# A change to a kernel

A Trainium2 kernel in Tile. Each change is traced through the code before it is run; then its result is given, and at the end why.

## The inputs

From the reference program:

~~~python
D_MODEL = 1024
BATCH = 1
SEQ = 512
DEPTH = 2
CHUNK = 64
Q_BLOCK = 128
N_HEADS = 4
HEAD_DIM = 128
BRANCH_W = N_HEADS * HEAD_DIM
RET_DK = HEAD_DIM
RET_DV = HEAD_DIM
GLA_DK = HEAD_DIM // 2
GLA_DV = HEAD_DIM
GLA_LOWRANK = 16
GLA_TAU = 16.0
FOX_D = HEAD_DIM
N_BRANCH = 3
D_FF = 2816
CONV_W = 3
ROPE_BASE = 10000.0
EPS = 1e-6
IN_SPLITS = (
    N_HEADS * RET_DK, N_HEADS * RET_DK, N_HEADS * RET_DV, N_HEADS * RET_DV,
    N_HEADS * GLA_DK, N_HEADS * GLA_DK, N_HEADS * GLA_DV, GLA_LOWRANK, N_HEADS * GLA_DV,
    N_HEADS * FOX_D, N_HEADS * FOX_D, N_HEADS * FOX_D, N_HEADS,
)
IN_W = sum(IN_SPLITS)
kernel_name = 'hybrid_ret_gla_fox_adaln_convffn'
F32 = jnp.float32
_drawn_inputs = setup_inputs
def setup_inputs(seed: int = 0) -> dict:
    key = jax.random.key(seed)
    ks = jax.random.split(key, 24)
    def nrm(k, shape, scale):
        return jax.random.normal(k, shape, F32) * scale
    L, D = DEPTH, D_MODEL
    return {
        'x': nrm(ks[0], (BATCH, SEQ, D), 1.0),
        'c': nrm(ks[1], (BATCH, D), 1.0),
        'norm1_g': 1.0 + nrm(ks[2], (L, D), 0.02),
        'norm2_g': 1.0 + nrm(ks[3], (L, D), 0.02),
        'w_ada': nrm(ks[4], (L, D, 6 * D), 0.5 * D ** -0.5),
        'b_ada': nrm(ks[5], (L, 6 * D), 0.02),
        'w_in': nrm(ks[6], (L, D, IN_W), D ** -0.5),
        'w_gla_a2': nrm(ks[7], (L, GLA_LOWRANK, N_HEADS * GLA_DK), GLA_LOWRANK ** -0.5),
        'b_gla_a': nrm(ks[8], (L, N_HEADS * GLA_DK), 0.1),
        'b_fox_f': 1.0 + nrm(ks[9], (L, N_HEADS), 0.1),
        'ret_norm_g': 1.0 + nrm(ks[10], (L, N_HEADS * RET_DV), 0.02),
        'gla_norm_g': 1.0 + nrm(ks[11], (L, GLA_DV), 0.02),
        'q_norm_g': 1.0 + nrm(ks[12], (L, FOX_D), 0.02),
        'k_norm_g': 1.0 + nrm(ks[13], (L, FOX_D), 0.02),
        'w_br': nrm(ks[14], (L, N_BRANCH, BRANCH_W, D), BRANCH_W ** -0.5),
        'w_mg': nrm(ks[15], (L, D, N_BRANCH * D), D ** -0.5),
        'b_mg': nrm(ks[16], (L, N_BRANCH * D), 0.02),
        'w_o': nrm(ks[17], (L, D, D), D ** -0.5),
        'w_up': nrm(ks[18], (L, D, 2 * D_FF), D ** -0.5),
        'w_conv': nrm(ks[19], (L, CONV_W, D_FF), CONV_W ** -0.5),
        'b_conv': nrm(ks[20], (L, D_FF), 0.02),
        'w_down': nrm(ks[21], (L, D_FF, D), D_FF ** -0.5),
    }
def setup_inputs(seed=0):
    import zlib
    import numpy as np
    out = dict(_drawn_inputs(seed))
    spreads = {}
    factors = {'norm1_g': 5.813,
     'norm2_g': 6.748,
     'b_gla_a': 7.698,
     'b_fox_f': 8.0,
     'ret_norm_g': 8.0,
     'gla_norm_g': 8.0,
     'q_norm_g': 8.0,
     'k_norm_g': 8.0,
     'b_mg': 8.0,
     'b_conv': 8.0}
    for name, (base, spread) in spreads.items():
        noise = np.random.default_rng([zlib.crc32(name.encode()), seed]).standard_normal(out[name].shape)
        drawn = base * np.exp(spread * noise) if base else spread * noise
        out[name] = jnp.asarray(drawn.astype(out[name].dtype))
    for name, factor in factors.items():
        out[name] = (out[name] * factor).astype(out[name].dtype)
    return out
~~~

## The kernel

This version passes the check below.

~~~python
from contextlib import ExitStack
import concourse.bass as bass
import concourse.tile as tile
from concourse import mybir
from concourse._compat import with_exitstack
F32 = mybir.dt.float32
F32R = mybir.dt.float32r
BF16 = mybir.dt.bfloat16
AF = mybir.ActivationFunctionType
ALU = mybir.AluOpType
AX = mybir.AxisListType
E_ = ("e", 0)
P0 = ("p", 0)
P1 = ("p", 1)
P2 = ("p", 2)
L = 2
GB0 = 8
NA = 3
D = 1024
S = 512
NH = 4
HD = 128
DFF = 2816
KD = D // 128
KFF = DFF // 128
NB = S // 128
EPS = 1e-6
GKW = 276
UW = 1024
PC = {}
_o = 0
for _n, _w in (("g1", 8), ("g2", 8), ("bada", 48), ("bmg", 24), ("cw0", 22), ("cw1", 22), ("cw2", 22),
               ("cb", 22), ("retg", 4), ("glag", 1), ("qg", 1), ("kg", 1), ("foxb", 1)):
    PC[_n] = (_o, _w)
    _o += _w
NP = _o
CC = {}
_o = 0
for _n, _w in (("ident", 128), ("suf", 128), ("mask", 128), ("ind", 2),
               ("eps", 1), ("heps", 1), ("one", 1), ("mhalf", 1)):
    CC[_n] = (_o, _w)
    _o += _w
NC = _o
@with_exitstack
def tile_hybrid_layers(ctx: ExitStack, tc: tile.TileContext, xT, cvec, wall, wada, par, a2, cst, tabs, out):
    nc = tc.nc
    PS = bass.MemoryType.PSUM
    const = ctx.enter_context(tc.tile_pool(name="const", bufs=1))
    slots = ctx.enter_context(tc.tile_pool(name="slots", bufs=NSLOT))
    wr_p = ctx.enter_context(tc.tile_pool(name="wr", bufs=4))
    wh_p = ctx.enter_context(tc.tile_pool(name="wh", bufs=4))
    wl_p = ctx.enter_context(tc.tile_pool(name="wl", bufs=4))
    sm_p = ctx.enter_context(tc.tile_pool(name="sm", bufs=2))
    psm = ctx.enter_context(tc.tile_pool(name="psm", bufs=8 - NA, space=PS))
    psa = ctx.enter_context(tc.tile_pool(name="psa", bufs=NA, space=PS))
    V, A, G, T, Q = nc.vector, nc.scalar, nc.gpsimd, nc.tensor, nc.sync
    def slot(nm, dt=F32):
        return slots.tile([128, S], dt, tag="slot", name=nm)
    def bm(nm="bm"):
        return psm.tile([128, S], F32, tag="m", name=nm)
    live = [0]
    def free(n=1):
        live[0] -= n
    def ba(nm="ba"):
        live[0] += 1
        return psa.tile([128, S], F32, tag="a", name=nm)
    C = const.tile([128, NC], F32, tag="cst", name="cst")
    def cc(n):
        o, w = CC[n]
        return C[:, o:o + w]
    P_l = [const.tile([128, NP], F32, tag=f"par{l}", name=f"par{l}") for l in range(L)]
    def pp(l, n, i=0, w=1):
        o, _ = PC[n]
        return P_l[l][:, o + i:o + i + w]
    mod = [const.tile([128, 48], F32, tag=f"mod{l}", name=f"mod{l}") for l in range(L)]
    der = [const.tile([128, 32], F32, tag=f"der{l}", name=f"der{l}") for l in range(L)]
    a2t = [const.tile([21, 256], F32, tag=f"a2{l}", name=f"a2{l}") for l in range(L)]
    cact = const.tile([128, D], F32, tag="cact", name="cact")
    crow = const.tile([1, D], F32, tag="crow", name="crow")
    ones = const.tile([128, 128], F32, tag="ones", name="ones")
    warm = const.tile([128, S], BF16, tag="warm", name="warm")
    x = [const.tile([128, S], F32, tag=f"x{k}", name=f"x{k}") for k in range(KD)]
    state = {"prep": 0, "dma": 0}
    raw, wgt = {}, {}
    NU = wall.shape[0]
    def dma_to(u):
        while state["dma"] < min(u, NU):
            i = state["dma"]
            raw[i] = wr_p.tile([128, UW], F32, tag="wr", name="wr")
            Q.dma_start(out=raw[i], in_=wall[i])
            state["dma"] += 1
    def prep_to(u):
        while state["prep"] < min(u, NU):
            i = state["prep"]
            dma_to(i + 1)
            hi = wh_p.tile([128, UW], F32R, tag="wh", name="wh")
            lo = wl_p.tile([128, UW], F32R, tag="wl", name="wl")
            r = raw.pop(i)
            A.copy(hi, r)
            V.tensor_tensor(lo, r, hi.bitcast(F32), op=ALU.subtract)
            wgt[i] = (hi, lo)
            state["prep"] += 1
    ada0 = {}
    ada_jobs = []
    ada_raw = []
    def ada_dma():
        if ada_jobs and not ada_raw:
            l, b, post = ada_jobs.pop(0)
            r = wr_p.tile([128, D], F32, tag="wr", name="ar")
            Q.dma_start(out=r, in_=wada[l * 48 + b])
            ada_raw.append((l, b, post, r))
    def ada_sum(l, b, r):
        V.scalar_tensor_tensor(out=r, in0=r, scalar=1.0, in1=cact, op0=ALU.mult, op1=ALU.mult,
                               accum_out=mod[l][:, b:b + 1])
    def ada_step():
        if ada_raw:
            l, b, post, r = ada_raw.pop(0)
            ada_sum(l, b, r)
            if post:
                post()
        ada_dma()
    def ada_need(l, sec):
        while any(j[:2] <= (l, sec * 8 + 7) for j in ada_raw + ada_jobs):
            ada_step()
    def ada_fin(l, sec, k0, k1):
        m = mod[l][:, sec * 8 + k0:sec * 8 + k1]
        b = pp(l, "bada", sec * 8 + k0, k1 - k0)
        if sec in (1, 4):
            V.scalar_tensor_tensor(out=m, in0=m, scalar=1.0, in1=b, op0=ALU.add, op1=ALU.add)
            V.tensor_tensor(m, m, pp(l, "g1" if sec == 1 else "g2", k0, k1 - k0), op=ALU.mult)
        else:
            V.tensor_tensor(m, m, b, op=ALU.add)
    for l in range(L):
        for sec in ((0, 1, 2, 3, 4, 5) if l else (2, 3, 4, 5)):
            for b in range(8):
                ada_jobs.append((l, sec * 8 + b, (lambda l=l, sec=sec: ada_fin(l, sec, 0, 8)) if b == 7 else None))
    def setup_layer(l):
        Q.dma_start(out=P_l[l], in_=par[l])
        Q.dma_start(out=a2t[l], in_=a2[l])
    def derive(l):
        d = der[l]
        V.tensor_scalar(d[:, 0:24], pp(l, "bmg", 0, 24), 0.5, None, op0=ALU.mult)
        V.tensor_scalar(d[:, 24:28], pp(l, "retg", 0, 4), 0.5, None, op0=ALU.mult)
        V.tensor_scalar(d[:, 28:29], pp(l, "glag"), 0.5, None, op0=ALU.mult)
        V.tensor_scalar(d[:, 29:30], pp(l, "qg"), float(HD) ** -0.5, None, op0=ALU.mult)
    pend = []
    active = []
    queue = []
    def flush():
        while pend:
            pend.pop(0)()
    def advance(kind):
        for g in list(active):
            t = g[1]
            if g[2] or t[0] != kind:
                continue
            if kind == "p" and live[0] + t[1] > NA:
                return
            if len(t) > 2 and not all(t[2]()):
                return
            g[2] = True
            g[1] = next(g[0], None)
            if g[1] is None:
                active.remove(g)
    def tick(n=1, fl=True):
        if fl:
            flush()
        for g in active:
            g[2] = False
        for _ in range(n):
            if queue and len(active) < 8 and tickcount[0] % rate[0] == 0:
                it = queue.pop(0)
                active.append([it, next(it), False])
        advance("e")
        advance("p")
        if ada_on[0] and tickcount[0] % 3 == 2:
            ada_step()
        tickcount[0] += 1
    tickcount = [0]
    rate = [1]
    ada_on = [True]
    def drain():
        flush()
        while active or queue:
            tick(1)
    def mm3(o, wh, wl, ah, al, first, last):
        T.matmul(o, lhsT=wh, rhs=ah, start=first, stop=False)
        T.matmul(o, lhsT=wh, rhs=al, start=False, stop=False)
        T.matmul(o, lhsT=wl, rhs=ah, start=False, stop=last)
    LA = 3
    cur = [0]
    hfree = {}
    def unit():
        u = cur[0]
        prep_to(u + 1)
        dma_to(u + LA)
        cur[0] += 1
        return wgt.pop(u)
    def ahead():
        prep_to(cur[0] + 2)
        dma_to(cur[0] + LA + 1)
    def col_block(act, evac, half=True, ticks=1):
        ahead()
        wh, wl = unit()
        o = bm()
        for kc in range(KD):
            sl = slice(kc * 128, kc * 128 + 128)
            mm3(o, wh[:, sl], wl[:, sl], act[kc][0], act[kc][1], kc == 0, kc == KD - 1)
            if kc == 3:
                tick(ticks)
        pend.append(lambda: evac(o))
        tick(ticks, False)
    HS = (slice(0, S // 2), slice(S // 2, S))
    FULL = slice(0, S)
    def square_acc(k, acc, ts=FULL):
        if k == 0:
            A.activation(acc[:, ts], x[k][:, ts], AF.Square)
        else:
            t = slot("sq")
            A.activation(t[:, ts], x[k][:, ts], AF.Square)
            V.tensor_tensor(acc[:, ts], acc[:, ts], t[:, ts], op=ALU.add)
    class Norm:
        def __init__(self, acc):
            self.acc = acc
            self.ps = bm("nrm")
            self.pb = bm("nrmb")
            self.rb = slot("rb")
            self.v = sm_p.tile([128, 4], F32, tag="v", name="v")
            self.r = sm_p.tile([128, 4], F32, tag="r", name="r")
        def sums(self, b0, b1):
            for b in range(b0, b1):
                T.matmul(self.ps[:, b:b + 1], lhsT=self.acc[:, b * 128:b * 128 + 128], rhs=ones[:, 0:1],
                         start=True, stop=True)
            v, r = self.v[:, b0:b1], self.r[:, b0:b1]
            V.tensor_scalar(v, self.ps[:, b0:b1], 1.0 / D, EPS, op0=ALU.mult, op1=ALU.add)
            G.tensor_tensor(r, v, cc("mhalf").to_broadcast([128, b1 - b0]), op=ALU.pow)
        def spread(self, b0, b1):
            for b in range(b0, b1):
                T.matmul(self.pb[:, b * 128:b * 128 + 128], lhsT=self.r[:, b:b + 1].to_broadcast([128, 128]),
                         rhs=cc("ident"), start=True, stop=True)
            ts = slice(b0 * 128, b1 * 128)
            A.copy(self.rb[:, ts], self.pb[:, ts])
    def h_alloc():
        return [(slot("hhi", F32R), slot("hlo", F32R)) for _ in range(KD)]
    def h_a(l, sec, k, rb, h, ts):
        Acol = mod[l][:, (sec + 1) * 8 + k:(sec + 1) * 8 + k + 1]
        Bcol = mod[l][:, sec * 8 + k:sec * 8 + k + 1]
        t = slot("ht")
        V.scalar_tensor_tensor(out=t[:, ts], in0=x[k][:, ts], scalar=Acol, in1=rb[:, ts], op0=ALU.mult, op1=ALU.mult)
        A.activation(h[k][0][:, ts], t[:, ts], AF.Identity, bias=Bcol)
        return t
    def h_b(l, sec, k, t, h, ts):
        Bcol = mod[l][:, sec * 8 + k:sec * 8 + k + 1]
        V.scalar_tensor_tensor(out=h[k][1][:, ts], in0=t[:, ts], scalar=Bcol, in1=h[k][0][:, ts].bitcast(F32),
                               op0=ALU.add, op1=ALU.subtract)
    def ada0_sums(kc):
        for i in range(2):
            part = sm_p.tile([128, 2], F32, tag="part", bufs=4, name="part")
            for q in range(2):
                r = ada0[kc, i, q]
                V.scalar_tensor_tensor(out=r, in0=r, scalar=1.0, in1=cact[:, q * S:q * S + S], op0=ALU.mult,
                                       op1=ALU.mult, accum_out=part[:, q:q + 1])
            m = mod[0][:, i * 8 + kc:i * 8 + kc + 1]
            G.tensor_tensor(m, part[:, 0:1], part[:, 1:2], op=ALU.add)
            G.tensor_tensor(m, m, pp(0, "bada", i * 8 + kc), op=ALU.add)
            if i:
                G.tensor_scalar(m, m, 1.0, None, op0=ALU.add)
                G.tensor_tensor(m, m, pp(0, "g1", kc), op=ALU.mult)
    def head_group(l, sec, nm, h, half):
        live[0] += NA
        GB = GB0 if not half else 6
        banks = [bm() for _ in range(GB - NA)] + [psa.tile([128, S], F32, tag="a", name="ga") for _ in range(NA)]
        got = {}
        def mms(kc, hf):
            ts = FULL if hf is None else HS[hf]
            for b in range(GB):
                f = kc * GB + b
                if f // 8 not in got:
                    ahead()
                    got[f // 8] = unit()
                wh, wl = got[f // 8]
                sl = slice((f % 8) * 128, (f % 8) * 128 + 128)
                o = banks[b][:, ts]
                st = kc == 0 and hf != 1
                sp = kc == KD - 1
                kw = {} if hf is None else {"skip_group_check": True}
                T.matmul(o, lhsT=wh[:, sl], rhs=h[kc][0][:, ts], start=st, stop=False, **kw)
                T.matmul(o, lhsT=wh[:, sl], rhs=h[kc][1][:, ts], start=False, stop=False, **kw)
                T.matmul(o, lhsT=wl[:, sl], rhs=h[kc][0][:, ts], start=False, stop=sp, **kw)
        if not half:
            ada0_sums(0)
            t = h_a(l, sec, 0, nm.rb, h, FULL)
            prep_to(1)
            ada0_sums(1)
            h_b(l, sec, 0, t, h, FULL)
            for kc in range(KD):
                if kc + 1 < KD:
                    t = h_a(l, sec, kc + 1, nm.rb, h, FULL)
                    if kc + 2 < KD:
                        ada0_sums(kc + 2)
                    h_b(l, sec, kc + 1, t, h, FULL)
                mms(kc, None)
        else:
            hq = [(1, 0), (2, 0), (3, 0), (0, 1), (1, 1)]
            for kc in range(2, KD):
                hq += [(kc + 2, 0)] * (kc + 2 < KD) + [(kc, 1)]
            hp = []
            def hc(n=1):
                for _ in range(n):
                    if hq:
                        kc, hf = hq.pop(0)
                        hp.append((kc, hf, h_a(l, sec, kc, nm.rb, h, HS[hf])))
                    if hp and (len(hp) > 1 or not hq):
                        kc, hf, t = hp.pop(0)
                        h_b(l, sec, kc, t, h, HS[hf])
            hc(2)
            mms(0, 0)
            nm.sums(2, 4)
            hc()
            mms(1, 0)
            nm.spread(2, 4)
            hc(2)
            mms(2, 0)
            for kc in range(KD):
                hc()
                mms(kc, 1)
                hc()
                if kc + 3 < KD:
                    mms(kc + 3, 0)
        return banks
    def tail_blocks(js, n, wof, act, upd, sq, acc, nxt):
        flush()
        os = {j: bm() for j in js}
        todo = {0: [], 1: []}
        for hf in (0, 1):
            for j in js:
                for kc in range(n):
                    def f(hf=hf, j=j, kc=kc):
                        wh, wl = wof(j, kc)
                        mm3(os[j][:, HS[hf]], wh, wl, act[kc][0][:, HS[hf]], act[kc][1][:, HS[hf]], kc == 0, kc == n - 1)
                        if kc == n - 1:
                            upd(j, os[j], HS[hf])
                            sq(j, acc, HS[hf])
                    todo[hf].append(f)
        for f in todo[0]:
            f()
        t = todo[1]
        for f in t[:7]:
            f()
        nm = Norm(acc)
        nm.sums(0, 2)
        for f in t[7:12]:
            f()
        nm.spread(0, 2)
        nxt(nm)
        for f in t[12:]:
            f()
        return nm
    def split(src, nm, scale=None):
        hi = slot(nm + "h", F32R)
        lo = slot(nm + "l", F32R)
        if scale is None:
            A.copy(hi, src)
            V.tensor_tensor(lo, src, hi.bitcast(F32), op=ALU.subtract)
        else:
            A.activation(hi, src, AF.Copy, scale=scale)
            V.scalar_tensor_tensor(out=lo, in0=src, scalar=scale, in1=hi.bitcast(F32), op0=ALU.mult, op1=ALU.subtract)
        return hi, lo
    def layer(l, nm, h):
        R = {}
        def qk_norm(i):
            raw_t = R["qk", i]
            sq = slot("qsq")
            yield E_
            A.activation(sq, raw_t, AF.Square)
            yield P1
            ps = ba("qn")
            T.matmul(ps, lhsT=ones, rhs=sq, start=True, stop=True)
            yield E_
            y, t, v = slot("qy"), sq, slot("qv")
            A.activation(y, ps, AF.Ln, bias=cc("eps"), scale=1.0 / HD)
            A.activation(v, ps, AF.Identity, bias=cc("heps"), scale=-0.5 / HD)
            A.activation(y, y, AF.Exp, scale=-0.5)
            V.tensor_tensor(t, y, y, op=ALU.mult)
            V.tensor_tensor(t, t, v, op=ALU.mult)
            free()
            V.scalar_tensor_tensor(out=y, in0=t, scalar=1.5, in1=y, op0=ALU.add, op1=ALU.mult)
            g = der[l][:, 29:30] if i < 4 else pp(l, "kg")
            V.scalar_tensor_tensor(out=raw_t, in0=raw_t, scalar=g, in1=y, op0=ALU.mult, op1=ALU.mult)
            R["qn", i] = True
        banks = head_group(l, 0, nm, h, l > 0)
        if l == 0:
            setup_layer(1)
            derive(1)
        def qk_evac(i):
            def f(o):
                R["qk", i] = slot("qk")
                if i % 2:
                    A.copy(R["qk", i], o)
                else:
                    V.tensor_copy(R["qk", i], o)
                queue.append(qk_norm(i))
            return f
        ahead()
        A.preload_act_table_set("natural_log_exp_and_others")
        for i, o in enumerate(banks):
            qk_evac(i)(o)
        free(NA)
        def tok_group(nunits, kper, width, evac):
            flush()
            os = [bm() for _ in range(NB)]
            k = 0
            for _ in range(nunits):
                ahead()
                wh, wl = unit()
                for kk in range(min(kper, KD - k)):
                    ws = slice(kk * width, kk * width + width)
                    for b in range(NB):
                        bs = slice(b * 128, b * 128 + 128)
                        o = os[b][:, 0:width]
                        T.matmul(o, lhsT=h[k][0][:, bs], rhs=wh[:, ws], start=k == 0, stop=False)
                        T.matmul(o, lhsT=h[k][0][:, bs], rhs=wl[:, ws], start=False, stop=False)
                        T.matmul(o, lhsT=h[k][1][:, bs], rhs=wh[:, ws], start=False, stop=k == KD - 1)
                    k += 1
                    if kk == 0:
                        tick()
                tick(1, False)
            for b in range(NB):
                pend.append(lambda b=b: evac(b, os[b]))
        def v_evac(nm):
            def f(b, o):
                R[nm, b] = slot(nm)
                if b % 2:
                    A.copy(R[nm, b], o)
                else:
                    V.tensor_copy(R[nm, b], o)
            return f
        def gk_evac(b, o):
            if b == 0:
                R["gk"] = [slot("gk"), slot("gk")]
                R["sml"] = sm_p.tile([128, NB, 20], F32, tag="sml", name="sml")
            A.copy(R["gk"][b // 2][:, (b % 2) * 256:(b % 2) * 256 + 256], o[:, 0:256])
            V.tensor_copy(R["sml"][:, b, :], o[:, 256:276])
            if b == NB - 1:
                queue.append(gates_item())
                queue.append(la_item(0))
                queue.append(la_item(1))
                for hh in range(NH):
                    for ib in range(NB):
                        queue.append(fox_item(hh, ib))
        def gates_item():
            yield P1
            ps = ba("smT")
            for b in range(NB):
                T.transpose(ps[0:20, b * 128:b * 128 + 128], in_=R["sml"][:, b, :], identity=cc("ident"))
            yield E_
            gl = slot("glrT")
            R["glrT"] = gl
            V.memset(gl[0:32, :], 1.0)
            V.tensor_copy(gl[0:20, :], ps[0:20, :])
            free()
            e = slot("fe")
            m = slot("fm")
            fb = pp(l, "foxb")[0:4]
            A.activation(e[0:4], gl[0:4], AF.Abs, bias=fb)
            A.activation(e[0:4], e[0:4], AF.Exp, scale=-1.0)
            A.activation(e[0:4], e[0:4], AF.Ln, bias=cc("one")[0:4])
            V.tensor_scalar(m[0:4], gl[0:4], fb, 0.0, op0=ALU.add, op1=ALU.min)
            yield E_
            V.tensor_tensor(m[0:4], m[0:4], e[0:4], op=ALU.subtract)
            V.memset(e[0:4], 1.0)
            cum = slot("cum")
            V.tensor_tensor_scan(cum[0:4], e[0:4], m[0:4], 0.0, op0=ALU.mult, op1=ALU.add)
            yield P1
            pc = ba("cumc")
            for b in range(NB):
                T.transpose(pc[:, b * 4:b * 4 + 4], in_=cum[0:4, b * 128:b * 128 + 128],
                            identity=cc("ident")[0:4, 0:4])
            cb = [slot("cumb") for _ in range(NH)]
            for hh in range(NH):
                Q.dma_start(out=cb[hh], in_=cum[hh:hh + 1, None, :].to_broadcast([1, 128, S]))
            yield E_
            R["cumc"] = sm_p.tile([128, 16], F32, tag="cumc", name="cumc")
            V.tensor_copy(R["cumc"], pc[:, 0:16])
            free()
            R["cumb"] = cb
        R["la"] = [None, None]
        R["kd"] = [None, None]
        R["an"] = [None, None]
        def la_item(bp):
            yield ("p", 1, lambda: ["glrT" in R])
            ps = ba("la")
            for j in range(2):
                b = 2 * bp + j
                T.matmul(ps[:, j * 256:j * 256 + 256], lhsT=R["glrT"][0:21, b * 128:b * 128 + 128], rhs=a2t[l],
                         start=True, stop=True)
            yield E_
            e, la = slot("lae"), slot("la")
            A.activation(e, ps, AF.Abs)
            A.activation(e, e, AF.Exp, scale=-1.0)
            A.activation(e, e, AF.Ln, bias=cc("one"))
            V.tensor_scalar(la, ps, 0.0, None, op0=ALU.min)
            free()
            yield E_
            V.tensor_tensor(la, la, e, op=ALU.subtract)
            yield P2
            pS, pa = ba("laS"), ba("lan")
            for j in range(2):
                T.matmul(pS[:, j * 256:j * 256 + 256], lhsT=cc("suf"), rhs=la[:, j * 256:j * 256 + 256],
                         start=True, stop=True)
            for p in range(2):
                for j in range(2):
                    o = p * 4 + j * 2
                    T.matmul(pa[:, o:o + 2], lhsT=la[:, j * 256 + p * 128:j * 256 + p * 128 + 128], rhs=cc("ind"),
                             start=True, stop=True)
            yield E_
            A.activation(e, pS, AF.Exp, scale=1.0 / 16.0)
            an = sm_p.tile([128, 8], F32, tag=f"an{bp}", name="an")
            A.activation(an, pa[:, 0:8], AF.Exp, scale=1.0 / 16.0)
            R["an"][bp] = an
            free(2)
            yield E_
            V.tensor_tensor(e, e, R["gk"][bp], op=ALU.mult)
            R["kd"][bp] = e
        def fox_item(hh, ib):
            w = (ib + 1) * 128
            qn, kn = R["qk", hh], R["qk", 4 + hh]
            yield ("p", 1, lambda: [("qn", hh) in R, ("qn", 4 + hh) in R, "cumb" in R])
            ps = ba("fs")
            T.matmul(ps[:, 0:w], lhsT=qn[:, ib * 128:w], rhs=kn[:, 0:w], start=True, stop=True)
            yield E_
            lt = slot("fl")
            st = sm_p.tile([128, 3], F32, tag="fst", bufs=6, name="fst")
            V.scalar_tensor_tensor(out=lt[:, 0:w], in0=ps[:, 0:w], scalar=R["cumc"][:, ib * 4 + hh:ib * 4 + hh + 1],
                                   in1=R["cumb"][hh][:, 0:w], op0=ALU.add, op1=ALU.subtract)
            V.tensor_tensor(lt[:, w - 128:w], lt[:, w - 128:w], cc("mask"), op=ALU.add)
            V.tensor_reduce(st[:, 0:1], lt[:, 0:w], axis=AX.X, op=ALU.max, negate=True)
            free()
            A.activation(lt[:, 0:w], lt[:, 0:w], AF.Exp, bias=st[:, 0:1], accum_out=st[:, 1:2])
            yield E_
            V.reciprocal(st[:, 2:3], st[:, 1:2])
            V.tensor_scalar(lt[:, 0:w], lt[:, 0:w], st[:, 2:3], None, op0=ALU.mult)
            yield P1
            pt = ba("fT")
            for j in range(ib + 1):
                T.transpose(pt[:, j * 128:j * 128 + 128], in_=lt[:, j * 128:j * 128 + 128], identity=cc("ident"))
            yield E_
            pT = slot("fpT")
            A.copy(pT[:, 0:w], pt[:, 0:w])
            free()
            yield P0 if ib else P1
            if ib == 0:
                R["fo", hh] = ba("fo")
            po = R["fo", hh]
            for j in range(ib + 1):
                T.matmul(po[:, ib * 128:ib * 128 + 128], lhsT=R["fv", j][:, hh * 128:hh * 128 + 128],
                         rhs=pT[:, j * 128:j * 128 + 128], start=j == 0, stop=j == ib)
            if ib < NB - 1:
                return
            yield E_
            R["br", 2, hh] = split(po, "fb")
            free()
        def rot_evac(nm, i):
            def f(o):
                r = slot(nm)
                t = slot("rt")
                V.tensor_tensor(t[0:64], o[64:128], R["sin"][0:64], op=ALU.mult)
                V.tensor_tensor(t[64:128], o[0:64], R["sin"][64:128], op=ALU.mult)
                V.tensor_tensor(r, o, R["cos"], op=ALU.mult)
                V.tensor_tensor(r, r, t, op=ALU.add)
                R[nm, i] = r
            return f
        def gate_evac(nm, i):
            def f(o):
                g = slot(nm)
                A.activation(g, o, AF.Tanh, scale=0.5)
                V.scalar_tensor_tensor(out=g, in0=g, scalar=1.0, in1=o, op0=ALU.add, op1=ALU.mult)
                R[nm, i] = g
            return f
        def gq_evac(i):
            def f(o):
                R["gq", i] = slot("gq")
                A.activation(R["gq", i], o, AF.Copy, scale=0.125)
            return f
        R["st"] = {}
        def kv_item(p, half):
            yield ("p", 2, lambda: [R["kd"][half] is not None, ("gv", NB - 1) in R])
            pk = [ba("kv"), ba("kv")]
            for c in range(4):
                n = half * 4 + c
                b, p0 = n // 2, (n % 2) * 64
                for e in range(2):
                    co = (b % 2) * 256 + p * 128 + e * 64
                    T.matmul(pk[c % 2][e * 64:e * 64 + 64, c * 128:c * 128 + 128],
                             lhsT=R["kd"][half][p0:p0 + 64, co:co + 64],
                             rhs=R["gv", b][p0:p0 + 64, (2 * p + e) * 128:(2 * p + e) * 128 + 128],
                             start=True, stop=True)
            yield E_
            st = slot("st")
            R["st"][p, half] = st
            for c in range(4):
                n = half * 4 + c
                o = st[:, c * 128:c * 128 + 128]
                if n == 0:
                    V.tensor_copy(o, pk[0][:, 0:128])
                else:
                    pv = st[:, (c - 1) * 128:c * 128] if c else R["st"][p, half - 1][:, 384:512]
                    j = p * 4 + c
                    V.scalar_tensor_tensor(out=o, in0=pv, scalar=R["an"][half][:, j:j + 1],
                                           in1=pk[c % 2][:, c * 128:c * 128 + 128], op0=ALU.mult, op1=ALU.add)
            free(2)
            R["std", p, half] = True
        def head_out(br, hh, os, rs, mean, gain, gate):
            for b in range(NB):
                o = os[:, b * 128:b * 128 + 128]
                if mean is None:
                    V.tensor_scalar(o, o, rs[:, b:b + 1], None, op0=ALU.mult)
                else:
                    V.tensor_scalar(o, o, mean[:, b:b + 1], rs[:, b:b + 1], op0=ALU.add, op1=ALU.mult)
            yield P1
            pt = ba("oT")
            for b in range(NB):
                T.transpose(pt[:, b * 128:b * 128 + 128], in_=os[:, b * 128:b * 128 + 128], identity=cc("ident"))
            yield E_
            V.scalar_tensor_tensor(out=os, in0=pt, scalar=gain, in1=gate, op0=ALU.mult, op1=ALU.mult)
            free()
            yield E_
            R["br", br, hh] = split(os, "ob")
        def gla_item(hh):
            p, e = hh // 2, hh % 2
            yield ("p", 1, lambda: [("std", p, 1) in R, ("gq", p) in R])
            po = ba("go")
            for n in range(8):
                r0 = (n % 2) * 64
                T.matmul(po[r0:r0 + 64, (n // 2) * 128:(n // 2) * 128 + 128],
                         lhsT=R["gq", p][e * 64:e * 64 + 64, n * 64:n * 64 + 64],
                         rhs=R["st"][p, n // 4][e * 64:e * 64 + 64, (n % 4) * 128:(n % 4) * 128 + 128],
                         start=True, stop=True)
            yield E_
            os, dump = slot("gos"), slot("gsq")
            st = sm_p.tile([128, 8], F32, tag="gst", bufs=4, name="gst")
            for b in range(NB):
                A.activation(dump[:, b * 128:b * 128 + 128], po[:, b * 128:b * 128 + 128], AF.Square,
                             accum_out=st[:, b:b + 1])
            V.tensor_copy(os, po)
            free()
            yield E_
            V.tensor_scalar(st[:, 0:4], st[:, 0:4], 1.0 / HD, EPS, op0=ALU.mult, op1=ALU.add)
            G.tensor_tensor(st[:, 4:8], st[:, 0:4], cc("mhalf").to_broadcast([128, 4]), op=ALU.pow)
            yield ("e", 0, lambda: [("gg", hh) in R])
            yield from head_out(1, hh, os, st[:, 4:8], None, der[l][:, 28:29], R["gg", hh])
        def ret_item(hh, jb):
            w = S - jb * 128
            yield ("p", 1, lambda: [("rq", hh) in R, ("rk", hh) in R, ("rv", NB - 1) in R, ("dec", hh) in R])
            ps = ba("rs")
            T.matmul(ps[:, 0:w], lhsT=R["rk", hh][:, jb * 128:jb * 128 + 128], rhs=R["rq", hh][:, jb * 128:S],
                     start=True, stop=True)
            yield E_
            pt = slot("rP")
            V.tensor_tensor(pt[:, 0:w], ps[:, 0:w], R["dec", hh][:, 0:w], op=ALU.mult)
            R["rP", hh, jb] = pt
            free()
            yield P0 if jb else P1
            if jb == 0:
                R["ro", hh] = ba("ro")
            po = R["ro", hh]
            for j in range(jb + 1):
                T.matmul(po[:, jb * 128:jb * 128 + 128],
                         lhsT=R["rP", hh, j][:, (jb - j) * 128:(jb - j) * 128 + 128],
                         rhs=R["rv", j][:, hh * 128:hh * 128 + 128], start=j == 0, stop=j == jb)
            if jb < NB - 1:
                return
            yield E_
            os, dump = slot("ros"), slot("rsq")
            st = sm_p.tile([128, 12], F32, tag="rst", bufs=4, name="rst")
            for b in range(NB):
                A.activation(os[:, b * 128:b * 128 + 128], po[:, b * 128:b * 128 + 128], AF.Identity,
                             accum_out=st[:, b:b + 1])
            free()
            yield E_
            V.tensor_scalar(st[:, 0:4], st[:, 0:4], -1.0 / HD, None, op0=ALU.mult)
            for b in range(NB):
                A.activation(dump[:, b * 128:b * 128 + 128], os[:, b * 128:b * 128 + 128], AF.Square,
                             bias=st[:, b:b + 1], accum_out=st[:, 4 + b:5 + b])
            yield E_
            V.tensor_scalar(st[:, 4:8], st[:, 4:8], 1.0 / HD, EPS, op0=ALU.mult, op1=ALU.add)
            G.tensor_tensor(st[:, 8:12], st[:, 4:8], cc("mhalf").to_broadcast([128, 4]), op=ALU.pow)
            yield ("e", 0, lambda: [("rg", hh) in R])
            yield from head_out(0, hh, os, st[:, 8:12], st[:, 0:4], der[l][:, 24 + hh:25 + hh], R["rg", hh])
        for i in range(len(banks), 8):
            col_block(h, qk_evac(i))
        tok_group(4, 2, 512, v_evac("fv"))
        tok_group(3, 3, GKW, gk_evac)
        R["cos"], R["sin"] = slot("cos"), slot("sin")
        Q.dma_start(out=R["cos"], in_=tabs[0])
        Q.dma_start(out=R["sin"], in_=tabs[1])
        for i in range(2):
            col_block(h, gq_evac(i))
        tok_group(4, 2, 512, v_evac("gv"))
        for i in range(4):
            col_block(h, rot_evac("rq", i))
        for p in range(2):
            for half in range(2):
                queue.append(kv_item(p, half))
        for i in range(4):
            col_block(h, rot_evac("rk", i))
        for i in range(4):
            col_block(h, gate_evac("gg", i))
        for hh in range(NH):
            queue.append(gla_item(hh))
        tok_group(4, 2, 512, v_evac("rv"))
        for hh in range(NH):
            R["dec", hh] = slot("dec")
            Q.dma_start(out=R["dec", hh], in_=tabs[2 + hh])
        for i in range(4):
            col_block(h, gate_evac("rg", i))
        for hh in range(NH):
            for jb in range(NB):
                queue.append(ret_item(hh, jb))
        mixed = [None] * KD
        ma = [None] * KD
        order = (2, 1, 0)
        for bi, br in enumerate(order):
            if bi == 2:
                for _ in range(200):
                    if not (queue or active):
                        break
                    tick()
            while ("br", br, NH - 1) not in R:
                tick()
            for pr in range(KD // 2):
                gts = {}
                def sg_evac(i, j, gts=gts):
                    def f(o):
                        g = slot("mg")
                        A.activation(g, o, AF.Tanh, scale=0.5, bias=der[l][:, i * 8 + j:i * 8 + j + 1])
                        gts[j] = g
                    return f
                for j in (2 * pr, 2 * pr + 1):
                    col_block(h, sg_evac(br, j))
                ahead()
                wh, wl = unit()
                for jj in range(2):
                    j = 2 * pr + jj
                    o = bm()
                    for kc in range(NH):
                        sl = slice((jj * 4 + kc) * 128, (jj * 4 + kc) * 128 + 128)
                        bh, bl = R["br", br, kc]
                        mm3(o, wh[:, sl], wl[:, sl], bh, bl, kc == 0, kc == NH - 1)
                    def y_evac(o=o, j=j, bi=bi, gts=gts):
                        if bi == 0:
                            mixed[j] = slot("mix")
                            V.scalar_tensor_tensor(out=mixed[j], in0=gts[j], scalar=1.0, in1=o, op0=ALU.add,
                                                   op1=ALU.mult)
                        else:
                            g = gts[j]
                            V.scalar_tensor_tensor(out=g, in0=g, scalar=1.0, in1=o, op0=ALU.add, op1=ALU.mult)
                            V.tensor_tensor(mixed[j], mixed[j], g, op=ALU.add)
                            if bi == 2:
                                ma[j] = split(mixed[j], "mx", 0.5)
                    if jj:
                        tick(1, False)
                    pend.append(y_evac)
        flush()
        drain()
        h.clear()
        def updater(sec):
            def f(j, o, ts=FULL):
                V.scalar_tensor_tensor(out=x[j][:, ts], in0=o[:, ts], scalar=mod[l][:, sec * 8 + j:sec * 8 + j + 1],
                                       in1=x[j][:, ts], op0=ALU.mult, op1=ALU.add)
            return f
        upd = updater(2)
        ada_need(l, 2)
        acc2 = slot("acc")
        NT = 2
        for j in range(KD - NT):
            def up_evac(o, j=j):
                upd(j, o)
                square_acc(j, acc2)
            col_block(ma, up_evac)
        tw = {}
        for j in range(KD - NT, KD):
            ahead()
            tw[j] = unit()
        ada_need(l, 3)
        ada_need(l, 4)
        h2 = h_alloc()
        def first_h(sec, ll, hh):
            return lambda nm: h_b(ll, sec, 0, h_a(ll, sec, 0, nm.rb, hh, HS[0]), hh, HS[0])
        nm2 = tail_blocks(range(KD - NT, KD), KD,
                          lambda j, kc: (tw[j][0][:, kc * 128:kc * 128 + 128], tw[j][1][:, kc * 128:kc * 128 + 128]),
                          ma, upd, square_acc, acc2, first_h(3, l, h2))
        act = [None] * KFF
        def ff_evac(j, pu, pg):
            t = slot("fu")
            A.activation(t, pu, AF.Identity, bias=pp(l, "cb", j), scale=pp(l, "cw2", j))
            V.scalar_tensor_tensor(out=t[:, 1:S], in0=pu[:, 0:S - 1], scalar=pp(l, "cw1", j), in1=t[:, 1:S],
                                   op0=ALU.mult, op1=ALU.add)
            V.scalar_tensor_tensor(out=t[:, 2:S], in0=pu[:, 0:S - 2], scalar=pp(l, "cw0", j), in1=t[:, 2:S],
                                   op0=ALU.mult, op1=ALU.add)
            A.activation(t, t, AF.Silu)
            V.tensor_tensor(t, t, pg, op=ALU.mult)
            act[j] = split(t, "fa")
        fb = head_group(l, 3, nm2, h2, True)
        ahead()
        for j in range(3):
            pend.append(lambda j=j: ff_evac(j, fb[2 * j], fb[2 * j + 1]))
        free(NA)
        for j in range(3, KFF):
            hold = {}
            def pu_evac(o, hold=hold):
                hold["u"] = o
            def pg_evac(o, hold=hold, j=j):
                ff_evac(j, hold["u"], o)
            col_block(h2, pu_evac)
            col_block(h2, pg_evac)
        flush()
        h2.clear()
        upd5 = updater(5)
        ada_need(l, 5)
        last = l == L - 1
        acc3 = None if last else slot("acc")
        got = {}
        def wd(j, kc):
            f = j * KFF + kc
            if f // 8 not in got:
                ahead()
                got[f // 8] = unit()
            sl = slice((f % 8) * 128, (f % 8) * 128 + 128)
            return got[f // 8][0][:, sl], got[f // 8][1][:, sl]
        def store(j, ts=FULL):
            Q.dma_start(out=out[j * 128:j * 128 + 128, ts], in_=x[j][:, ts])
        for j in range(KD if last else KD - 1):
            o = bm()
            for kc in range(KFF):
                wh, wl = wd(j, kc)
                mm3(o, wh, wl, act[kc][0], act[kc][1], kc == 0, kc == KFF - 1)
                if kc % 4 == 3:
                    tick()
            def dn_evac(o=o, j=j):
                upd5(j, o)
                if last:
                    store(j)
                else:
                    square_acc(j, acc3)
            pend.append(dn_evac)
        flush()
        if last:
            return None, None
        ada_need(l + 1, 0)
        ada_need(l + 1, 1)
        hn = h_alloc()
        return tail_blocks([KD - 1], KFF, wd, act, upd5, square_acc, acc3, first_h(0, l + 1, hn)), hn
    with tc.manual_schedule():
        V.memset(warm, 0.0)
        V.memset(ones, 1.0)
        Q.dma_start(out=crow, in_=cvec)
        for k in range(KD):
            Q.dma_start(out=x[k], in_=xT[k * 128:k * 128 + 128, :])
        setup_layer(0)
        Q.dma_start(out=C, in_=cst)
        h = h_alloc()
        for k in range(KD):
            for i in range(2):
                for q in range(2):
                    ada0[k, i, q] = slot("ad")
                    Q.dma_start(out=ada0[k, i, q], in_=wada[i * 8 + k, :, q * S:q * S + S])
            dma_to(k + 1 if k < 3 else 4)
        wps = bm("warm")
        def heat(n):
            for _ in range(n):
                T.matmul(wps, lhsT=warm[:, 0:128], rhs=warm, start=True, stop=True)
        pc = [bm("cb"), bm("cb")]
        for i in range(2):
            T.matmul(pc[i], lhsT=ones[0:1, :], rhs=crow[0:1, i * S:i * S + S], start=True, stop=True)
        heat(12)
        acc = slot("acc")
        for k in range(KD):
            if k in (0, 2):
                A.activation(cact[:, k // 2 * S:k // 2 * S + S], pc[k // 2], AF.Silu)
            square_acc(k, acc)
        nm = Norm(acc)
        nm.sums(0, 4)
        heat(3)
        nm.spread(0, 4)
        heat(5)
        derive(0)
        for l in range(L):
            nm, h = layer(l, nm, h)
NSLOT = 63
def _layout(inputs):
    import numpy as np
    f = {k: np.asarray(v) for k, v in inputs.items()}
    w_in = f["w_in"]
    offs = {}
    o = 0
    for n, w in (("rq", 512), ("rk", 512), ("rv", 512), ("rg", 512), ("gq", 256), ("gk", 256), ("gv", 512),
                 ("glr", 16), ("gg", 512), ("fq", 512), ("fk", 512), ("fv", 512), ("ff", 4)):
        offs[n] = (o, o + w)
        o += w
    def blk(w, j):
        m = w[:, j * 128:(j + 1) * 128]
        return m.reshape(-1, 128, 128)
    units = []
    def put(tiles):
        units.append(np.concatenate(list(tiles), axis=1))
    for l in range(L):
        sec = {n: w_in[l][:, a:b] for n, (a, b) in offs.items()}
        qk = np.concatenate([sec["fq"], sec["fk"]], axis=1)
        gb = 6 if l else GB0
        flat = [blk(qk, b)[k] for k in range(KD) for b in range(gb)]
        for i in range(0, len(flat), 8):
            put(flat[i:i + 8])
        for b in range(gb, 8):
            put(blk(qk, b))
        def tok(w, kper):
            wd = w.shape[1]
            for k0 in range(0, KD, kper):
                t = [w[k * 128:(k + 1) * 128] for k in range(k0, min(k0 + kper, KD))]
                n = sum(a.shape[1] for a in t)
                if n < UW:
                    t.append(np.zeros((128, UW - n), np.float32))
                put(t)
        def cols(w):
            for j in range(w.shape[1] // 128):
                put(blk(w, j))
        tok(sec["fv"], 2)
        tok(np.concatenate([sec["gk"], sec["ff"], sec["glr"]], axis=1), 3)
        cols(sec["gq"])
        tok(sec["gv"], 2)
        cols(sec["rq"])
        cols(sec["rk"])
        cols(sec["gg"])
        tok(sec["rv"], 2)
        cols(sec["rg"])
        for br in (2, 1, 0):
            wg = f["w_mg"][l][:, br * D:(br + 1) * D]
            wb = f["w_br"][l, br]
            for pr in range(KD // 2):
                put(blk(wg, 2 * pr))
                put(blk(wg, 2 * pr + 1))
                put(list(blk(wb, 2 * pr)) + list(blk(wb, 2 * pr + 1)))
        cols(f["w_o"][l])
        wu = f["w_up"][l][:, :DFF]
        wg = f["w_up"][l][:, DFF:]
        grp = [blk(w, j) for j in range(3) for w in (wu, wg)]
        flat = [grp[b][k] for k in range(KD) for b in range(6)]
        for i in range(0, 48, 8):
            put(flat[i:i + 8])
        for j in range(3, KFF):
            put(blk(wu, j))
            put(blk(wg, j))
        tiles = [t for j in range(KD) for t in blk(f["w_down"][l], j)]
        for i in range(0, len(tiles), 8):
            put(tiles[i:i + 8])
    wall = np.stack(units)
    wada = np.ascontiguousarray(f["w_ada"].transpose(0, 2, 1)).reshape(L * 48, 128, D)
    par = np.zeros((L, 128, NP), np.float32)
    def pcol(l, n, v):
        a, w = PC[n]
        par[l, :, a:a + w] = v.reshape(w, 128).T
    for l in range(L):
        pcol(l, "g1", f["norm1_g"][l])
        pcol(l, "g2", f["norm2_g"][l])
        pcol(l, "bada", f["b_ada"][l])
        pcol(l, "bmg", f["b_mg"][l])
        for i in range(3):
            pcol(l, f"cw{i}", f["w_conv"][l, i])
        pcol(l, "cb", f["b_conv"][l])
        pcol(l, "retg", f["ret_norm_g"][l])
        pcol(l, "glag", f["gla_norm_g"][l])
        pcol(l, "qg", f["q_norm_g"][l])
        pcol(l, "kg", f["k_norm_g"][l])
        par[l, 0:4, PC["foxb"][0]] = f["b_fox_f"][l]
    a2 = np.zeros((L, 21, 256), np.float32)
    a2[:, 4:20] = f["w_gla_a2"]
    a2[:, 20] = f["b_gla_a"]
    cst = np.zeros((128, NC), np.float32)
    def cput(n, v):
        a, w = CC[n]
        cst[:, a:a + w] = v
    ar = np.arange(128)
    same = (ar[:, None] // 64) == (ar[None, :] // 64)
    cput("ident", np.eye(128))
    cput("suf", same & (ar[:, None] > ar[None, :]))
    cput("mask", np.where(ar[:, None] >= ar[None, :], 0.0, -1e30))
    cput("ind", (ar[:, None] // 64) == np.arange(2)[None, :])
    cput("eps", EPS)
    cput("heps", -0.5 * EPS)
    cput("one", 1.0)
    cput("mhalf", -0.5)
    half = HD // 2
    inv = np.float32(10000.0) ** (-np.arange(half, dtype=np.float32) / np.float32(half))
    ang = (np.arange(S, dtype=np.float32)[:, None] * inv[None, :]).T
    cos, sin = np.cos(ang), np.sin(ang)
    tabs = np.zeros((6, 128, S), np.float32)
    tabs[0] = np.concatenate([cos, cos])
    tabs[1] = np.concatenate([-sin, sin])
    lg = np.log1p(-np.exp2(-5.0 - np.arange(4, dtype=np.float64)))
    j = np.arange(128)[:, None]
    i = np.arange(S)[None, :]
    later = i // 64 > j // 64
    intra = i // 64 == j // 64
    for hh in range(NH):
        dec = np.where(intra, np.exp(np.abs(i - j) * lg[hh]), np.where(later, np.exp((i - j) * lg[hh]), 0.0))
        tabs[2 + hh] = dec * float(HD) ** -0.5
    return {
        "xT": np.ascontiguousarray(f["x"][0].T), "cvec": np.ascontiguousarray(f["c"]), "wall": wall, "wada": wada,
        "par": par, "a2": a2, "cst": cst, "tabs": tabs,
    }
def kernel(**inputs):
    import numpy as _np
    import concourse.bacc as _bacc
    import concourse.tile as _tile
    from concourse import mybir as _mybir
    from concourse.bass_utils import run_bass_kernel_spmd as _run
    arrays = _layout(inputs)
    nc = _bacc.Bacc("TRN2", target_bir_lowering=False, num_devices=1)
    args = [nc.dram_tensor(n, a.shape, _mybir.dt.from_np(a.dtype), kind="ExternalInput").ap() for n, a in arrays.items()]
    out = nc.dram_tensor("out", (D, S), _mybir.dt.float32, kind="ExternalOutput").ap()
    with _tile.TileContext(nc) as tc:
        tile_hybrid_layers(tc, *args, out)
    r = _run(nc, [arrays], core_ids=[0])
    return _np.ascontiguousarray(r.results[0]["out"].T)[None]
~~~

## The check

Each version is built for the chip and then run in the instruction-level simulator with its race detector on. The run must end, and the outputs must be finite and agree with the reference within bounds. A version can fail by a data race, a semaphore race, a deadlock, NaN or inf, wrong values, a read of memory that it has not written, or a refusal by the build. The simulator fills memory that was never written with NaN and refuses most reads of bytes that still belong to an earlier tile. Tile gives a tile its slot at its first write; tiles of one tag take their slots in the order in which the code first writes them, while other ready work may be reordered; a deadlock over slots is found when the kernel is built. The race detector takes semaphore waits and drains, with what follows from them, as order. Queue order serves between TensorE's matmuls and transposes, except in the row-tile case below; on another engine it does not order a compute instruction's write after an earlier compute instruction's read, whatever the distance. It also counts as data races, when nothing orders them, two engines on one PSUM bank and 32-partition quadrant, reads included; two matmuls from different row tiles of one tiling mode into one bank and quadrant; and two Pool instructions in which different Q7 cores both read or both write the same 16 partitions, the cores being counted from each operand's start partition. A wait on an engine's compute instruction covers its earlier compute instructions. Most reads of SBUF or PSUM bytes last written under another tensor's name are refused, padding included.

## Change 1, to the kernel above

~~~diff
--- before.py
+++ after.py
@@ -173,7 +173,7 @@
                 active.append([it, next(it), False])
         advance("e")
         advance("p")
-        if ada_on[0] and tickcount[0] % 3 == 2:
+        if ada_on[0] and tickcount[0] % 2 == 1:
             ada_step()
         tickcount[0] += 1
     tickcount = [0]
@@ -187,18 +187,16 @@
         T.matmul(o, lhsT=wh, rhs=ah, start=first, stop=False)
         T.matmul(o, lhsT=wh, rhs=al, start=False, stop=False)
         T.matmul(o, lhsT=wl, rhs=ah, start=False, stop=last)
-    LA = 3
     cur = [0]
-    hfree = {}
+    depth = [3]
+    def ahead():
+        prep_to(cur[0] + depth[0])
+        dma_to(cur[0] + depth[0] + 2)
     def unit():
         u = cur[0]
         prep_to(u + 1)
-        dma_to(u + LA)
         cur[0] += 1
         return wgt.pop(u)
-    def ahead():
-        prep_to(cur[0] + 2)
-        dma_to(cur[0] + LA + 1)
     def col_block(act, evac, half=True, ticks=1):
         ahead()
         wh, wl = unit()
@@ -269,6 +267,7 @@
     def head_group(l, sec, nm, h, half):
         live[0] += NA
         GB = GB0 if not half else 6
+        depth[0] = 2
         banks = [bm() for _ in range(GB - NA)] + [psa.tile([128, S], F32, tag="a", name="ga") for _ in range(NA)]
         got = {}
         def mms(kc, hf):
@@ -327,6 +326,7 @@
                 hc()
                 if kc + 3 < KD:
                     mms(kc + 3, 0)
+        depth[0] = 3
         return banks
     def tail_blocks(js, n, wof, act, upd, sq, acc, nxt):
         flush()
@@ -389,6 +389,7 @@
             V.scalar_tensor_tensor(out=raw_t, in0=raw_t, scalar=g, in1=y, op0=ALU.mult, op1=ALU.mult)
             R["qn", i] = True
         banks = head_group(l, 0, nm, h, l > 0)
+        ada_on[0] = False
         if l == 0:
             setup_layer(1)
             derive(1)
@@ -539,7 +540,7 @@
             A.activation(lt[:, 0:w], lt[:, 0:w], AF.Exp, bias=st[:, 0:1], accum_out=st[:, 1:2])
             yield E_
             V.reciprocal(st[:, 2:3], st[:, 1:2])
-            V.tensor_scalar(lt[:, 0:w], lt[:, 0:w], st[:, 2:3], None, op0=ALU.mult)
+            A.activation(lt[:, 0:w], lt[:, 0:w], AF.Copy, scale=st[:, 2:3])
             yield P1
             pt = ba("fT")
             for j in range(ib + 1):
@@ -567,7 +568,7 @@
                 V.tensor_tensor(t[0:64], o[64:128], R["sin"][0:64], op=ALU.mult)
                 V.tensor_tensor(t[64:128], o[0:64], R["sin"][64:128], op=ALU.mult)
                 V.tensor_tensor(r, o, R["cos"], op=ALU.mult)
-                V.tensor_tensor(r, r, t, op=ALU.add)
+                G.tensor_tensor(r, r, t, op=ALU.add)
                 R[nm, i] = r
             return f
         def gate_evac(nm, i):
@@ -717,6 +718,7 @@
         for hh in range(NH):
             for jb in range(NB):
                 queue.append(ret_item(hh, jb))
+        ada_on[0] = True
         mixed = [None] * KD
         ma = [None] * KD
         order = (2, 1, 0)
~~~

### Trace

**Step 1. The hunks.**
- `tick`: `ada_step` on odd ticks rather than every third. Touches tag `wr`, `mod`.
- `ahead`/`unit`: `LA` gives way to `depth[0]`. `ahead` becomes `prep_to(cur+depth)`, `dma_to(cur+depth+2)`, and `unit` loses its `dma_to`. Touches tags `wr`, `wh`, `wl`, 4 slots each.
- `head_group`: depth 2 on entry, 3 on exit.
- `ada_on[0] = False` after the q/k head group, True again after the `ret_item`s are queued.
- `fox_item`: the normalising multiply moves from Vector to Scalar; touches `lt`, `st[:, 2:3]`.
- `rot_evac`: the last add moves to Pool; touches `r`, `t`.

**Step 2. Tag `wr`.** After `ahead` at cur=N with depth 3, units up to N+2 are prepped and DMAs reach N+4, so the unread raws are N+3 and N+4. One `ar` tile may be held in `ada_raw` while `ada_on` is False. That is three tiles in 4 slots. The next `prep_to` pops one before `dma_to` adds one. At the start `dma_to(4)` fills all four, but no tick has yet run, so no `ar` exists, and `prep_to` reads unit 0 before unit 4 is requested. The slots suffice.

**Step 3. Ada values in time?** With steps off for most of a layer, could `mod` be read early? `ada_need(l, 2)`, `ada_need(l, 3)`, `ada_need(l, 4)`, `ada_need(l, 5)` and `ada_need(l + 1, 0)`/`(l + 1, 1)` loop until the matching jobs, a held `ada_raw` included, are done. The `ada_fin` post runs on block 7 of each section. Closed.

**Step 4. Pool add.** `G.tensor_tensor(r, r, t)` has three fp32 SBUF operands starting at partition 0; PSUM `o` was read by Vector beforehand. Both halves of `t` are written first, `r` too. Tile sets the Vector-to-Pool wait from the accesses. Legal.

**Step 5. Scalar multiply.** `A.activation(..., AF.Copy, scale=st[:, 2:3])`: a `[128,1]` pointer scale is an operand the ScalarE page of the Trainium skill describes ("ScalarE: Activation LUTs"). `st[:, 2:3]` comes from `V.reciprocal` just above, and the cross-engine wait is Tile's. Copy is a filler function in each set. The in-place range `0:w` is the same. No fault.

**Step 6. Slots of `wh`/`wl`, plain blocks.** `ahead` at cur=N writes unit N+2, which needs the slot of N-2. In `col_block`, the matmuls of N-1 and N-2 are already emitted. `tok_group` and the branch units likewise consume each unit before fetching the next. Fine.

**Step 7. Head group, half form (GB=6).** Units by kc: 0:{0}, 1:{0,1}, 2:{1,2}, 3:{2}, 4:{3}, 5:{3,4}, 6:{4,5}, 7:{5}. Depth 2: fetching u writes u+1 and needs u-3.
- Unit 3 is fetched in `mms(4, 0)`, after `mms(1, 1)`; unit 4 takes unit 0's slot, whose users kc 0 and 1 are complete.
- Unit 4 is fetched in `mms(5, 0)`, after `mms(2, 1)`; unit 1 is done.
- Unit 5 is fetched in `mms(6, 0)`, after `mms(3, 1)`; unit 2 is done.

Depth 2 holds here. On exit at depth 3, cur=N writes N+1 and N+2, reusing N-3 and N-2, all consumed.

**Step 8. First tail (w_o).** Let H be the first unit of the next head group; `tw[6]`=H-2, `tw[7]`=H-1. The second `ahead`, at cur=H-1, writes H+1, needing H-3, which is block 5's and was consumed by `col_block`. Live afterwards: H-2, H-1, H, H+1, exactly four. Nothing is fetched inside this `tail_blocks`. In the head group, fetching H writes nothing new; fetching H+1 writes H+2 after the tail released H-2. Fits.

**Step 9. Second tail (w_down, layer 0, j=7).** `f = j * KFF + kc` runs 154..175. Base D: f 154..159 (kc 0..5) use D+19, 160..167 use D+20, 168..175 use D+21. This tail runs all of hf=0, then all of hf=1, so D+19 is read again in hf=1, while `got` is filled during hf=0.
- j=6, f=152: `ahead` at cur=D+19 has prepped D+19, D+20, D+21.
- hf=0, kc=6, f=160: `ahead` at cur=D+20, `prep_to(D+23)` writes D+22 into the slot of D+18 (f 144..151, all in j=6, emitted). Live: D+19, D+20, D+21, D+22, four of four.
- hf=0, kc=14, f=168: `ahead` at cur=D+21, `prep_to(D+24)` writes D+23. It needs D+19.

Does anything release D+19 by then? Its remaining readers are hf=1, kc 0..5, in `for f in t[:7]`, emitted only after `todo[0]` ends. Layer 1's units exist, so `NU` does not cap it. At the old depth of 2 this call wrote only D+22, over D+18, and D+23 waited until the next layer.

**Step 10. Can order rescue it?** The body is under `tc.manual_schedule()`, whose definition is not printed; taken as code order, the allocation of D+23 comes before the matmuls that free D+19. On the queues the same circle appears. `V.tensor_tensor(lo, ...)` for D+23 waits for hf=1 matmuls reading D+19's `wl`. Those write the same bank `os[7]` that Vector's `upd(j, os[j], HS[0])` reads, and that `upd` stands behind the D+23 subtract on Vector. Engines other than TensorE are strict FIFO (the Trainium skill, "TensorE: Matmul & The Clock Gate"), and same-bank accesses of two engines are serialized. Only a reordering scheduler that moved `upd` ahead of the prep could break the circle.

**Step 11. Weighing.** The Pool add, Scalar scale and ada switch close. The fault is the depth of 3 left in force for the w_down tail: five weight units needed in four slots, with the fifth's first write placed before the first's last read. It depends on the code order, not on timing, and arises once, at the end of layer 0. The forecast is a slot deadlock, expected to be found when the kernel is built; the remaining doubt is whether the unseen scheduling mode keeps code order.

Verdict before the run: it deadlocks (chance of passing: 7 in 100).

### Result

The version deadlocked.

~~~text
DeadlockException: Deadlock detected!
Tile wh_7105 (needed by I-7107, InstTensorCopy from kernel.py::99) is waiting for a slot of tag 'wh' (without tag= or offset=, a tile's tag is its name) of pool 'wh' (bufs=4); all of that tag's slots are held by wh_6964, wh_6994, wh_7024, wh_7075.
Tile wr_7315 (needed by I-7316, InstDMACopy from kernel.py::90) is waiting for a slot of tag 'wr' (without tag= or offset=, a tile's tag is its name) of pool 'wr' (bufs=4); all of that tag's slots are held by wr_7028, wr_7079, wr_7109, wr_7274.
If the tiles on a line above must be live at the same time, raise bufs= for their tag or give some of them another tag.
  line 1023, in kernel: with _tile.TileContext(nc) as tc:
~~~

## Trying a fix

Step 9 found it: D+19 to D+22 are wh_6964, wh_6994, wh_7024 and wh_7075, and wh_7105 is D+23. Its blocked copy I-7107 keeps raw wr_7028 unread, so wr_7315 starves too. The repair needs depth 2 from the start of that tail, leaving depth 3 elsewhere.

~~~diff
--- before.py
+++ after.py
@@ -853,4 +853,5 @@
         ada_need(l + 1, 1)
         hn = h_alloc()
+        depth[0] = 2
         return tail_blocks([KD - 1], KFF, wd, act, upd5, square_acc, acc3, first_h(0, l + 1, hn)), hn
     with tc.manual_schedule():
~~~

At f=168 the call now prepares only D+22, over the finished D+18, so D+19 to D+22 fill exactly four slots. D+23 is written in the next head group, after hf=1 has read D+19. That group keeps depth 2 and restores 3 on exit. Raw tiles stay at two or three of four. The remaining risk is a hidden refusal or race in the Pool add, the pointer-scaled Copy or the w_o tail, whose four live units leave no spare. Chance of passing: 87 in 100.

The patched version passed the check.

The pass confirms that holding the depth at 2 through the layer 0 `w_down` tail removes the deadlock, and that no second fault was hidden behind it. The patch cures the fault and gives up one unit of look-ahead there; the rest of the change stays. The Pool add, the Scalar multiply and the ada switch were not tested alone, and the patched version was not run on a chip.

## Why change 1 failed

The rule comes from the pool's slot count and is in the message: a new tile of a tag waits while all of that tag's slots are held, so its first write waits for the last read of the tile it replaces, and that read must not in turn wait for work that stands behind the write. Here it does: the hf=1 matmuls that read D+19 write the bank that `upd(j, os[j], HS[0])` reads, and that `upd` stands on Vector behind the subtract for D+23. Before the change, `prep_to(cur[0] + 2)` kept the newest unit of this tail on a slot whose unit no half pass would read again.

On a chip. The build stops while the instructions are being ordered, so no program exists and nothing reaches a chip.

The trace in hindsight. The forecast was right, by the true cause. Step 9 decided it and holds. Step 10 leaned on the unprinted `manual_schedule`; the result settles that no reordering rescued the allocation. By the code, the DMA into wr_7315 belongs to the next head group, so the Sync queue had gone on past the blocked copy; what holds the hf=1 matmuls back is therefore the circle of Step 10, not the code order of the allocation alone. Step 8's finding that the `w_o` tail fits at depth 3 was borne out: the patched version leaves that tail at depth 3 and passes. The failing build did not test the clean findings on the Pool add and the Scalar multiply, but the patched version keeps both.

To carry over. When a change deepens a weight prefetch, count live units per pool tag at each place that reads a unit twice, such as a tail that walks its columns in two half passes: it is safe to place the first write of the newest unit after the last read of the unit whose slot it takes. Placed before it, the write deadlocks when that read waits, through a queue or a shared bank, for work behind the write.
